# A change to a kernel

A Trainium2 kernel in Tile. Each change is traced through the code before it is run; then its result is given, and at the end why.

## The inputs

From the reference program:

~~~python
D_MODEL = 1024
BATCH = 1
SEQ = 512
DEPTH = 2
GRID_W = 64
CTX_LEN = 256
MIX_WIDTH = D_MODEL
RET_WIDTH = MIX_WIDTH // 2
POOL_WIDTH = MIX_WIDTH - RET_WIDTH
RET_HEADS = 4
RET_HEAD_DIM = RET_WIDTH // RET_HEADS
RET_CHUNK = 128
POOL_WINDOWS = (2, 4, 8, 16)
POOL_GROUPS = len(POOL_WINDOWS)
POOL_GROUP_DIM = POOL_WIDTH // POOL_GROUPS
IN_PROJ_WIDTH = 4 * RET_WIDTH + POOL_WIDTH
IN_PROJ_SPLITS = (RET_WIDTH, 2 * RET_WIDTH, 3 * RET_WIDTH, 4 * RET_WIDTH)
N_GROUPS = 4
EXPERTS_PER_GROUP = 8
N_EXPERTS = N_GROUPS * EXPERTS_PER_GROUP
TOP_K = 2
EXPERT_FF = D_MODEL // 2
MOE_BLOCK = 128
ROPE_BASE = 10000.0
NORM_EPS = 1e-6
kernel_name = "hybrid_retention_pool_hmoe_dit"
_drawn_inputs = setup_inputs
def setup_inputs(seed: int = 0) -> dict:
    key = jax.random.key(seed)
    ks = jax.random.split(key, 24)
    f32 = jnp.float32
    def nrm(k, shape, scale):
        return jax.random.normal(k, shape, f32) * scale
    gamma0 = 1.0 - 2.0 ** (-5.0 - np.arange(RET_HEADS, dtype=np.float32))
    logit0 = jnp.asarray(np.log(gamma0 / (1.0 - gamma0)), f32)
    return {
        "x": nrm(ks[0], (BATCH, SEQ, D_MODEL), 1.0),
        "c": nrm(ks[1], (BATCH, D_MODEL), 1.0),
        "ctx": nrm(ks[2], (BATCH, CTX_LEN, D_MODEL), 1.0),
        "c_ctx": nrm(ks[3], (D_MODEL,), 1.0),
        "ada_w": nrm(ks[4], (DEPTH, D_MODEL, 6 * D_MODEL), 0.5 * D_MODEL ** -0.5),
        "ada_b": nrm(ks[5], (DEPTH, 6 * D_MODEL), 0.02),
        "norm1_g": 1.0 + nrm(ks[6], (DEPTH, D_MODEL), 0.1),
        "w_in": nrm(ks[7], (DEPTH, D_MODEL, IN_PROJ_WIDTH), D_MODEL ** -0.5),
        "decay_fwd": logit0[None, :] + nrm(ks[8], (DEPTH, RET_HEADS), 0.05),
        "decay_bwd": logit0[None, :] + nrm(ks[9], (DEPTH, RET_HEADS), 0.05),
        "pool_w": nrm(ks[10], (DEPTH, POOL_GROUPS, POOL_GROUP_DIM, POOL_GROUP_DIM), POOL_GROUP_DIM ** -0.5),
        "pool_scale": 1.0 + nrm(ks[11], (DEPTH, POOL_WIDTH), 0.1),
        "w_out": nrm(ks[12], (DEPTH, MIX_WIDTH, D_MODEL), MIX_WIDTH ** -0.5),
        "norm2_g": 1.0 + nrm(ks[13], (DEPTH, D_MODEL), 0.1),
        "router_g_w": nrm(ks[14], (DEPTH, D_MODEL, N_GROUPS), D_MODEL ** -0.5),
        "router_g_b": nrm(ks[15], (DEPTH, N_GROUPS), 0.01),
        "router_e_w": nrm(ks[16], (DEPTH, D_MODEL, N_EXPERTS), D_MODEL ** -0.5),
        "router_e_b": nrm(ks[17], (DEPTH, N_EXPERTS), 0.01),
        "exp_w_gate": nrm(ks[18], (DEPTH, N_EXPERTS, D_MODEL, EXPERT_FF), D_MODEL ** -0.5),
        "exp_w_up": nrm(ks[19], (DEPTH, N_EXPERTS, D_MODEL, EXPERT_FF), D_MODEL ** -0.5),
        "exp_w_down": nrm(ks[20], (DEPTH, N_EXPERTS, EXPERT_FF, D_MODEL), EXPERT_FF ** -0.5),
        "final_norm_g": 1.0 + nrm(ks[21], (D_MODEL,), 0.1),
    }
def setup_inputs(seed=0):
    import zlib
    import numpy as np
    out = dict(_drawn_inputs(seed))
    spreads = {}
    factors = {'router_g_b': 32.017, 'router_e_b': 6.64}
    for name, (base, spread) in spreads.items():
        noise = np.random.default_rng([zlib.crc32(name.encode()), seed]).standard_normal(out[name].shape)
        drawn = base * np.exp(spread * noise) if base else spread * noise
        out[name] = __import__('jax').numpy.asarray(drawn.astype(out[name].dtype))
    for name, factor in factors.items():
        out[name] = (out[name] * factor).astype(out[name].dtype)
    return out
~~~

## The kernel

This version passes the check below. Parts that the changes do not touch are left out, as marked.

~~~python
import math
from contextlib import ExitStack
import concourse.bass as bass
import concourse.tile as tile
from concourse import mybir
from concourse._compat import with_exitstack
F32 = mybir.dt.float32
F16 = mybir.dt.float16
BF16 = mybir.dt.bfloat16
I32 = mybir.dt.int32
U32 = mybir.dt.uint32
AF = mybir.ActivationFunctionType
ALU = mybir.AluOpType
AX = mybir.AxisListType
ET = mybir.EngineType
D = 1024
NLAT = 512
NCTX = 256
DEPTH = 2
H = 4
KC = 8
NE = 32
FF = 512
CAP = 96
WS = 64.0
IWS = 1.0 / WS
VS = 1024.0
EPS = 1e-6
KSC = 128.0 ** -0.5
# ... lines 30 to 36 stand in the diff
@with_exitstack
def kernel_body(ctx: ExitStack, tc: tile.TileContext, a: dict, out: bass.AP):
    nc = tc.nc
    pc = ctx.enter_context(tc.tile_pool(name="const", bufs=1))
    pg = ctx.enter_context(tc.tile_pool(name="g", bufs=NG))
    prw = ctx.enter_context(tc.tile_pool(name="r", bufs=NR))
    pw = ctx.enter_context(tc.tile_pool(name="w", bufs=10))
    ps_ = ctx.enter_context(tc.tile_pool(name="s", bufs=6))
    pp = ctx.enter_context(tc.tile_pool(name="p", bufs=8, space=bass.MemoryType.PSUM))
    pd = ctx.enter_context(tc.tile_pool(name="d", bufs=1, space=bass.MemoryType.DRAM))
    ctx.enter_context(tc.manual_schedule())
    def G(shape, dt, name):
        return pg.tile(shape, dt, name=name, tag="G")
    def R(shape, dt, name):
        return prw.tile(shape, dt, name=name, tag="R")
    def W(shape, dt, name="wt"):
        return pw.tile(shape, dt, name=name, tag="W")
    def S(shape, dt=F32, name="st"):
        return ps_.tile(shape, dt, name=name, tag="S")
    def P(shape, name="pt"):
        return pp.tile(shape, F32, name=name, tag="P")
# ... lines 58 to 63 stand in the diff
            return ("ada", l, s, c), a["ada0"][l, c], [128, 4, 512]
        return ("ada", l, s, c), a["ada_w"][l, :, 2048:4096].rearrange("(p c) f -> p c f", c=KC)[:, c, :], [128, 2048]
    def mod_item(l, sec, q):
        return ("mod", l, sec, q), a["ada_w"][l, :, sec * D:(sec + 1) * D].rearrange(
            "(p c) f -> p c f", c=KC)[:, 2 * q:2 * q + 2, :], [128, 2, D]
    def win_item(l, g, hf):
        return ("win", l, g, hf), a["w_in"][l, g, hf * 512:(hf + 1) * 512, :].rearrange(
            "(c p) f -> p c f", p=128), [128, 4, 512]
    def wout_item(l, n, hf):
        return ("wout", l, n, hf), a["w_out"][l, hf * 512:(hf + 1) * 512, n * 512:(n + 1) * 512].rearrange(
            "(c p) f -> p c f", p=128), [128, 4, 512]
    def exp_item(l, e, m, hf):
        if m < 2:
            src = a[("exp_w_gate", "exp_w_up")[m]][l, e, hf * 512:(hf + 1) * 512, :].rearrange(
                "(p c) f -> p c f", c=4)
            return ("exp", l, e, m, hf), src, [128, 4, 512]
        src = a["exp_w_down"][l, e, hf * 256:(hf + 1) * 256, :].rearrange("(c p) f -> p c f", p=128)
        return ("exp", l, e, m, hf), src, [128, 2, 1024]
# ... lines 82 to 92 left out
    for l in range(DEPTH):
        if l:
            items += [win_item(l, g, hf) for g in (4, 0) for hf in range(2)]
        else:
            for n in (0, 1, "w0", 2, 3, "w1", 4, 5, 6, 7):
                items.append(win_item(0, 4, int(n[1])) if isinstance(n, str) else ada_item(0, 0, n))
        for n in range(20):
            mi, sub = divmod(n, 4)
            if sub < 2 and l <= mi < 4:
                items.append(win_item(l, MATS[mi + 1], sub))
            if mi == 4 and sub >= 2:
# ... lines 104 to 112 stand in the diff
        while st["nl"] < len(items) and st["nl"] - st["ng"] < st["depth"]:
            key, src, shape = items[st["nl"]]
            t = R(shape, F32, "raw")
            nc.sync.dma_start(out=t, in_=src)
            raws[key] = t
            st["nl"] += 1
    def get(*key):
        assert items[st["ng"]][0] == key, (items[st["ng"]][0], key)
        if key not in raws:
            st["depth"] = max(st["depth"], 1)
            pump()
        t = raws.pop(key)
        st["ng"] += 1
        return t
# ... lines 127 to 156 left out
    tokv = cslice(6)
# ... lines 158 to 169 left out
    A.activation(sel[:, :, 0:2], cv, AF.Silu)
    ones_c = pc.tile([128, 1], F32, name="ones_c")
    V.memset(ones_c, 1.0 / 128.0)
    mhalf = pc.tile([128, 8], F32, name="mhalf")
    V.memset(mhalf, -0.5)
    ones32 = pc.tile([128, 32], F32, name="ones32")
    V.memset(ones32, 1.0)
    ones16 = pc.tile([128, 128], F16, name="ones16")
# ... lines 178 to 184 stand in the diff
    lg = pc.tile([128, 16], F32, name="lg")
    nlg = pc.tile([128, 16], F32, name="nlg")
    lg128 = pc.tile([128, 16], F32, name="lg128")
    cdec = pc.tile([128, 16], F32, name="cdec")
    kdec = pc.tile([128, 16], F32, name="kdec")
    def decay_tables():
        lgx = pc.tile([128, 4, 16], F32, name="lgx")
        u, z, z2, acc = (lgx[:, i, :] for i in range(4))
        V.tensor_scalar(u, dec, -1.0, None, op0=ALU.mult)
        V.tensor_tensor(u, u, dec, op=ALU.max)
        A.activation(u, u, AF.Exp, scale=-1.0)
        V.tensor_scalar(z, u, 2.0, None, op0=ALU.add)
        V.reciprocal(z, z)
        V.tensor_tensor(z, z, u, op=ALU.mult)
        V.tensor_tensor(z2, z, z, op=ALU.mult)
# ... lines 200 to 205 left out
        V.tensor_tensor(acc, acc, z, op=ALU.mult)
        V.tensor_scalar(lg, dec, 0.0, None, op0=ALU.min)
        V.scalar_tensor_tensor(lg, acc, -2.0, lg, op0=ALU.mult, op1=ALU.add)
        V.tensor_scalar(nlg, lg, -1.0, None, op0=ALU.mult)
        V.tensor_scalar(lg128, lg, 128.0, None, op0=ALU.mult)
# ... lines 211 to 217 left out
    def ada_chunk(l, s, c):
# ... lines 219 to 221 left out
        pt = adaps[l, s]
        raw = get("ada", l, s, c)
# ... lines 224 to 239 left out
        V.tensor_tensor(bt, pt, bt, op=ALU.add)
# ... lines 241 to 252 left out
    def mod_chunk(l, sec, q):
        nv = 2 if l == 0 or sec < 2 else 1
        raw = get("mod", l, sec, q)
# ... lines 256 to 277 left out
    def mod_sums(keep=0):
        while len(mod_done) > keep:
            l, sec, nv = mod_done.pop(0)
# ... lines 281 to 324 left out
    def mod_rows(l, sec, nv=2, tmp_=True):
        t = (R if tmp_ else G)([128, nv, D], F32, "modrow")
        nc.scalar.dma_start(out=t, in_=modr[l][sec, 0:nv].unsqueeze(0).to_broadcast([128, nv, D]))
        return t
# ... lines 329 to 333 left out
        A.activation(sq, xin, AF.Square, accum_out=ss)
# ... lines 335 to 338 left out
        A.activation(hi, t, AF.Copy, scale=WS)
        V.scalar_tensor_tensor(lo, t, WS, hi, op0=ALU.mult, op1=ALU.subtract)
    convs = {}
    def conv_w(kind, l, g, hf):
        if hf == 0:
            convs[kind, l, g] = (G([128, KC, 512], F16, "whi"), G([128, KC, 512], F16, "wlo"))
        hi, lo = convs[kind, l, g]
        t = get(kind, l, g, hf)
        conv_half(t, hi[:, 4 * hf:4 * hf + 4, :], lo[:, 4 * hf:4 * hf + 4, :])
        pump()
    def mm3(o, lh, ll, rh, rl, first, last):
        T.matmul(o, lhsT=lh, rhs=rh, start=first, stop=False)
        T.matmul(o, lhsT=lh, rhs=rl, start=False, stop=False)
        T.matmul(o, lhsT=ll, rhs=rh, start=False, stop=last)
    def split(hi, lo, src, eng=None):
        A.activation(hi, src, AF.Copy)
        (eng or V).tensor_tensor(lo, src, hi, op=ALU.subtract)
    SEGS = ((0, 0, 4), (1, 4, 2))
    def x_transpose(xtiles, v, chunks, dst):
        nt = SEGS[v][2]
        pts = [P([128, 512], "xT") for _ in chunks]
# ... lines 360 to 363 left out
        for pt, c in zip(pts, chunks):
# ... lines 365 to 368 left out
    def mod_flush(keep=0):
        while len(mod_pend) > keep:
            lo, tmp, hi, eng = mod_pend.pop(0)
            eng.tensor_tensor(lo, tmp, hi, op=ALU.subtract)
    def modulate(l, hT, src, v, c, in_sbuf):
# ... lines 374 to 377 left out
        hi = hTh[:, c, :] if v == 0 else hTc[:, 0, c, :]
        lo = hTl[:, c, :] if v == 0 else hTc[:, 1, c, :]
        if in_sbuf:
            V.tensor_scalar(src, src, sc, sh, op0=ALU.mult, op1=ALU.add)
            A.activation(hi, src, AF.Copy)
            tmp = src
        else:
            tmp = W([128, 512], F32, "hmod")[:, :n]
# ... lines 386 to 389 left out
    def x_transpose_mod(l, xtiles, hT, v, chunks=range(KC)):
        nt = SEGS[v][2]
        gs_ = 4 if v == 0 else 2
        for c0 in chunks[::gs_]:
            pts = [P([128, 512], "xT") for _ in range(gs_)]
# ... lines 395 to 409 left out
        (eng or V).tensor_scalar(late[0], late[0], late[1], None, op0=ALU.mult)
    def proj_T(hT, wt, col, do_ctx=True, do_lat=True):
        hTh, hTl, hTc = hT
        hi, lo = wt
        sl = slice(col * 128, (col + 1) * 128)
# ... lines 415 to 424 left out
    def pool_lat(hT, wt, pls, chunks, groups=range(4)):
        hi, lo = wt
        for c in chunks:
            for g in groups:
                sl = slice(g * 128, (g + 1) * 128)
# ... lines 430 to 432 left out
        hi, lo = wt
        sl = slice(256, 384)
        for t0, nt in ((0, 4), (4, 2)):
# ... lines 436 to 468 left out
        A.activation(qf, iot, AF.Exp, scale=lg[:, kf:kf + 1], bias=lg[:, kf:kf + 1])
        A.activation(qb, iot, AF.Exp, scale=nlg[:, kb:kb + 1], bias=lg128[:, kb:kb + 1])
        V.tensor_tensor(dm, dm, ident, op=ALU.add)
# ... lines 472 to 476 left out
        for t0, nt in ((0, 4), (4, 2)):
# ... lines 478 to 489 left out
        for dst, k_, t in ((pA[:, 0], f, 4), (pA[:, 1], b, 5), (pA[:, 2], f, 5), (pA[:, 3], b, 4),
                           (pB[:, 0], f, 0), (pC[:, 0], b, 3), (pB[:, 1], f, 1), (pC[:, 1], b, 2),
                           (pB[:, 2], f, 2), (pC[:, 2], b, 1)):
            T.matmul(dst, lhsT=k_[:, t, :], rhs=vt[:, t, :], start=True, stop=True)
        V.tensor_copy(sg_[:, 0:2], pA[:, 0:2])
        add = [(pA[:, 2], pA[:, 3])] + [(pB[:, i], pC[:, i]) for i in range(3)]
# ... lines 496 to 500 left out
    def ret_scores(job):
# ... lines 502 to 504 left out
        for t0, nt in job["segs"]:
            pst = P([128, 4, 128], "pS")
            for i in range(nt):
                sl = slice((t0 + i) * 128, (t0 + i + 1) * 128)
# ... lines 509 to 512 left out
        for d, t0, nt in ((0, 0, 4), (1, 0, 4), (0, 5, 1), (1, 4, 1)):
            if t0 >= 4 and len(job["segs"]) < 2:
                continue
            sl = slice(t0 * 128, (t0 + nt) * 128)
            Q.tensor_tensor(r3(rt1[:, d, sl]), r3(qt[:, sl]), dtb[:, 1 + d:2 + d].to_broadcast([128, nt, 128]),
                            op=ALU.mult)
    def ret_o(job):
        vt, gt, rt1, sg_ = job["vt"], job["gt"], job["rt1"], job["st"]
        job["sq"], job["og"] = [], []
        for (t0, nt), sw in zip(job["segs"], job["sw"]):
            po = P([128, 512], "po")
            for i in range(nt):
                t = t0 + i
                sl = slice(t * 128, (t + 1) * 128)
# ... lines 527 to 541 left out
    def ret_mean(job):
        job["rs"] = []
        pm = P([128, 512], "pm")
        for (t0, nt), sq in zip(job["segs"], job["sq"]):
# ... lines 546 to 548 left out
        nt = sum(n for _, n in job["segs"])
        rs = S([128, 6], F32, "rs4")
# ... lines 551 to 553 left out
    def ret_out(job):
        rs = job["rs"]
        for (t0, nt), og in zip(job["segs"], job["og"]):
# ... lines 557 to 563 left out
    def pool_front(l, g, pl, pcx):
        w = WINS[g]
        nt = 808 if pcx is not None else 528
# ... lines 567 to 580 left out
        lo_, hi_ = 1, nt
        k_ = 2
        while k_ < w:
            d = k_ // 2
            lo_, hi_ = lo_ + d, hi_ - d
# ... lines 586 to 597 left out
    def pool_mm(pf, mix, pwt):
        l, g, cur, streams = pf
        for o, n, _, t0 in streams:
            pq = P([128, 512], "pq")
            T.matmul(pq[:, :n], lhsT=pwt[:, g, :], rhs=cur[:, o:o + n], start=True, stop=True)
            tmp = W([128, 512], F32, "pqs")
# ... lines 604 to 682 left out
    def out_and_route(l, mix, job, nt):
        mh, ml, mc = mix
        nv = 2 if nt > 4 else 1
        wts = [convs.pop(("wout", l, 0))]
        rt = Route(l, nt)
        h2 = []
# ... lines 689 to 712 left out
        def resid(i, n, eng):
# ... lines 714 to 716 left out
            tmp = W([128, 512], F32, "ytmp")
            V.tensor_tensor(tmp, pyt, rows[0][:, v, n * 512:(n + 1) * 512], op=ALU.mult)
            eng.tensor_tensor(xx[:, n * 512:(n + 1) * 512], xx[:, n * 512:(n + 1) * 512], tmp, op=ALU.add)
        def norm2(i, last):
# ... lines 721 to 723 left out
            if i % 2 == 0:
                h2.append(G([128, 2, 2, D], F16, f"h2_{i // 2}"))
            ht = h2[i // 2]
            for n in range(2):
                sl = slice(n * 512, (n + 1) * 512)
                hf_ = W([128, 512], F32, "h2f")
                xs_ = xx[:, sl].rearrange("q (p c) -> q c p", c=4)
# ... lines 731 to 737 stand in the diff
                    V.scalar_tensor_tensor(hv, xs_, ss, rows[1 + v][:, 1, sl].rearrange("q (c p) -> q c p", c=4),
                                           op0=ALU.mult, op1=ALU.mult)
                    (V if last else Q).tensor_tensor(hf_, hf_, rows[1 + v][:, 0, sl], op=ALU.add)
                hi, lo = ht[:, 0, i % 2, sl], ht[:, 1, i % 2, sl]
                A.activation(hi, hf_, AF.Copy)
# ... lines 743 to 748 stand in the diff
            nc.scalar.dma_start(out=xs[l][i * 128:(i + 1) * 128, :], in_=xx)
        def rt_tr(i, qs):
            for q in qs:
                pt = P([128, 4, 128], "h2p")
                for m in range(4):
                    c = 4 * q + m
                    T.transpose(pt[:, m, :], XS[i // 2][:, i % 2, c * 128:(c + 1) * 128], ident)
                hb = W([128, 512], F32, "h2T")
                A.copy(hb, pt.rearrange("p m n -> p (m n)"))
# ... lines 758 to 772 left out
        lows = []
# ... lines 774 to 825 left out
        for i in range(nt):
# ... lines 827 to 847 left out
            elif i:
                rt_mm(i - 1, lastt)
                if not lastt:
                    rt.choose(i - 1)
            if lastt:
                y_mm(i, 1, (4, 5), False)
                rt_tr(i, (0,))
                y_mm(i, 1, (6, 7), True)
            else:
                y_mm(i, 1, parts[1][1], True)
# ... lines 858 to 863 stand in the diff
                rt_logits(i - 1)
                rt.choose(i - 1)
                break
            square(i)
            if i == 0:
                conv_e(l, 0, 0, 1)
            if i >= nt - 3:
                conv_e(l, 0, 1, i - (nt - 3))
            if i % 2 == 0 and i and nt > i + 2:
                load_x(i // 2 + 1)
        st["depth"] = NR
# ... lines 875 to 880 stand in the diff
        pe = W([128, nt, CAP], F16, "pe")
        rt.choose(i, [lambda j=j: make_sel(pe, rt.posm[:, :, 0:1], (j,), V) for j in range(i)])
        g0 = gather_first(h2, pe, nt, range(2))
        low = norm2(i, True)
# ... lines 885 to 890 stand in the diff
    class Route:
        def __init__(self, l, nt):
            self.nt = nt
            self.tmp = G([128, nt, 232], F32, "rtmp")
            self.L = self.tmp[:, :, 0:40]
            V.memset(self.L[:, :, 36:40], -1e30)
            self.ix = W([128, nt, 16], U32, "rix")
            self.oh = W([128, nt, 32], F16, "roh")
# ... lines 899 to 904 stand in the diff
            g8, e8, em, pen, o1 = t[:, 40:48], t[:, 48:56], t[:, 56:88], t[:, 88:120], t[:, 120:152]
            gf, ef = t[:, 216:217], t[:, 217:219]
            between = list(between)
            def gap():
                if between:
                    between.pop(0)()
# ... lines 911 to 924 left out
            V.tensor_scalar(o1, iot32, ef[:, 0:1], None, op0=ALU.is_equal)
            V.scalar_tensor_tensor(self.oh[:, i], iot32, ef[:, 1:2], o1, op0=ALU.is_equal, op1=ALU.add)
        def positions(self, i0, i1):
            nt, oh = i1 - i0, self.oh
            pos = P([128, 512], "pos")[:, 0:nt * 32].rearrange("p (t e) -> p t e", e=32)
            for i in range(i0, i1):
                for j in range(i + 1):
# ... lines 932 to 937 stand in the diff
            gs, w1, w2, ex = (tmp[:, :, 220 + i] for i in range(4))
            def bc(x, n=32):
                return x.unsqueeze(2).to_broadcast([128, nt, n])
            V.tensor_tensor(g0, self.L[:, :, 32:36], bc(tmp[:, :, 40], 4), op=ALU.subtract)
# ... lines 942 to 948 stand in the diff
            V.reciprocal(gs, gs)
# ... lines 950 to 963 stand in the diff
            for j in range(nt):
                T.matmul(cnt, lhsT=ones16, rhs=self.oh[:, j, :], start=(j == 0), stop=(j == nt - 1))
            ov = self.ov
            nb, cu, cv_ = ov[:, 0], ov[:, 1], ov[:, 2]
            V.tensor_copy(cv_, cnt)
            V.tensor_scalar(nb, cv_, float(CAP), None, op0=ALU.is_gt)
            m = 2
            while m * CAP < nt * 128:
                V.scalar_tensor_tensor(nb, cv_, float(m * CAP), nb, op0=ALU.is_gt, op1=ALU.add)
                m += 1
            src, dst = nb, cu
            for k_ in (1, 2, 4, 8, 16):
                V.tensor_copy(dst[:, 0:k_], src[:, 0:k_])
                V.tensor_tensor(dst[:, k_:], src[:, k_:], src[:, 0:32 - k_], op=ALU.add)
                src, dst = dst, (cv_ if dst is cu else cu)
            self.nb, self.cum = nb, src
            V.tensor_copy(self.novi, src[0:1, 31:32])
    def make_sel(dst, posb, tiles, eng=None):
        for i in tiles:
            (eng or Q).tensor_scalar(dst[:, i, :], iot1, posb[:, i, :], None, op0=ALU.is_equal)
    def gather_mm(h2, pe, nt, tiles, pts):
        for k, pt in pts:
            q, r = divmod(k, 2)
            for m in range(4):
                c = 4 * q + m
                for i in tiles:
                    T.matmul(pt[:, m, :], lhsT=h2[i // 2][:, r, i % 2, c * 128:(c + 1) * 128],
                             rhs=pe[:, i, :], start=False, stop=(i == nt - 1 and m == 3))
# ... lines 992 to 999 stand in the diff
        gather_mm(h2, pe, nt, (nt - 1,), pts)
        xh = W([128, KC, CAP], F16, "xh")
        xl = W([128, KC, CAP], F16, "xl")
# ... lines 1003 to 1023 stand in the diff
        for i in range(nt):
            T.matmul(pv[0:CAP, 0:4], lhsT=pe[:, i, :], rhs=v4e(i), start=(i == 0), stop=(i == nt - 1))
        sv = S([128, 8], F32, "sv")
        si = S([128, 1], I32, "si")
        V.tensor_copy(sv[0:CAP, 0:1], pv[0:CAP, 0:1])
        V.tensor_reduce(sv[0:CAP, 1:2], pv[0:CAP, 1:4], axis=AX.X, op=ALU.add)
# ... lines 1030 to 1038 stand in the diff
        xh, xl = xe
        for f in range(4):
            sl = slice(f * 128, (f + 1) * 128)
            for c in range(KC):
                mm3(out_ps[:, f, :], hi[:, c, sl], lo[:, c, sl], xh[:, c, :], xl[:, c, :], c == 0, c == KC - 1)
    def act_gate(pg_):
# ... lines 1045 to 1077 stand in the diff
            yn = yt[0:CAP, n * 512:(n + 1) * 512]
            eng.tensor_tensor(yn, yn, gs[n], op=ALU.mult)
# ... lines 1080 to 1091 stand in the diff
        hi, lo = convs[l, e, m]
        t = get("exp", l, e, m, hf)
        k_ = 4 if m < 2 else 2
        conv_half(t, hi[:, k_ * hf:k_ * hf + k_, :], lo[:, k_ * hf:k_ * hf + k_, :])
        pump()
    def conv_hi(l, e, m, hf):
        k_ = 4 if m < 2 else 2
        sl = slice(k_ * hf, k_ * hf + k_)
        hi, lo = convs[l, e, m]
        t = get("exp", l, e, m, hf)
        A.activation(hi[:, sl, :], t, AF.Copy, scale=WS)
        return lo[:, sl, :], t, hi[:, sl, :]
    def conv_lo(low):
        lo, t, hi = low
        V.scalar_tensor_tensor(lo, t, WS, hi, op0=ALU.mult, op1=ALU.subtract)
        pump()
# ... lines 1108 to 1123 stand in the diff
            nov = vals[0]
            bc = pc.tile([128, 6], F32, name=f"bc{l}")
            eix = pc.tile([1, 1], I32, name=f"eix{l}")
            V.memset(bc[:, 0:1], -1.0)
            with tc.If(nov > 0):
                with tc.For_i(0, nov) as _i:
                    V.tensor_scalar(bc[:, 0:1], bc[:, 0:1], 1.0, None, op0=ALU.add)
                    cmp, eq = rt.ov[:, 3], rt.ov[:, 4]
                    V.tensor_scalar(cmp, rt.cum, bc[:, 0:1], None, op0=ALU.is_le)
# ... lines 1133 to 1145 left out
                    pb, vf = wt[:, 256:256 + nt].unsqueeze(2), wt[:, 264:264 + nt]
                    V.tensor_tensor(pm, posm, eqb, op=ALU.mult)
                    V.tensor_reduce(pb[:, :, 0], pm, axis=AX.X, op=ALU.add)
                    V.tensor_scalar(pb[:, :, 0], pb[:, :, 0], bc[:, 3:4], None, op0=ALU.subtract)
                    vb = W([128, nt, 4], F16, "vb2")
                    for q in range(4):
                        V.tensor_tensor(pm, v4[:, :, :, q], eqb, op=ALU.mult)
                        V.tensor_reduce(vf, pm, axis=AX.X, op=ALU.add)
# ... lines 1154 to 1161 stand in the diff
                        hi, lo = (w.rearrange("p (c n) -> p c n", c=KC if m < 2 else 4) for w in wb)
                        nm = ("exp_w_gate", "exp_w_up", "exp_w_down")[m]
                        rr, k_ = (512, 4) if m < 2 else (256, 2)
                        for hf in range(2):
                            raw = rawb.rearrange("p (c n) -> p c n", c=k_)
                            nc.sync.dma_start(out=raw, in_=a[nm][l, bass.ds(ev, 1), hf * rr:(hf + 1) * rr, :].rearrange(
                                "a (p c) f -> p (a c) f" if m < 2 else "a (c p) f -> p (a c) f", p=128))
                            conv_half(raw, hi[:, k_ * hf:k_ * hf + k_, :], lo[:, k_ * hf:k_ * hf + k_, :])
                        return hi, lo
                    pgt = P([128, 4, CAP], "pgate")
                    gate_up(weights(0), xe, pgt)
# ... lines 1173 to 1184 stand in the diff
            for i in range(4):
                eng.dma_start(out=xl[i // 2][:, i % 2, :], in_=xs[l][i * 128:(i + 1) * 128, :])
        def sel_transposed(pe):
            pt = P([128, 512], "pst")
            for i in range(4):
                T.matmul(pt[0:CAP, i * 128:(i + 1) * 128], lhsT=pe[:, i, :], rhs=ident16, start=True, stop=True)
# ... lines 1191 to 1206 stand in the diff
        def add_last(selT, yh):
            for i in range(4):
                for n in range(2):
                    sl = slice(n * 512, (n + 1) * 512)
                    pt = P([128, 512], "pcm")
                    for r in range(2):
                        T.matmul(pt, lhsT=selT[0:CAP, i * 128:(i + 1) * 128], rhs=yh[0:CAP, r, sl],
                                 start=(r == 0), stop=(r == 1))
# ... lines 1215 to 1279 stand in the diff
    pump()
    dtabs = decay_tables()
    next(dtabs)
    norm_in_place(xt)
    V.tensor_scalar(iot1, iot[:, 0:CAP], 1.0, None, op0=ALU.add)
    V.tensor_scalar(tri16, dtab, 0.0, None, op0=ALU.is_gt)
    V.tensor_copy(ident16, ident)
    V.tensor_scalar(dpos, dtab, 0.0, None, op0=ALU.max)
# ... lines 1288 to 1301 left out
    raw = get("win", 0, 4, 0)
# ... lines 1303 to 1343 left out
    h2, rt, pe0 = out_and_route(0, mix, job, 6)
# ... lines 1345 to 1352 left out
    for hf in range(2):
# ... lines 1354 to 1360 left out
    h2, rt, pe0 = out_and_route(1, mix, job, 4)
# ... lines 1362 to 1365 left out
    xl = moe(1, h2, rt, pe0, 4, load_fg)
# ... lines 1367 to 1375 left out
def _constants(np):
# ... lines 1377 to 1398 left out
    tokv = (np.arange(6)[None, :] * 128 + p[:, None] + 1).astype(f)
# ... lines 1400 to 1406 left out
def _arrays(inputs):
# ... lines 1408 to 1413 left out
    gn = g["norm1_g"].reshape(DEPTH, 1, KC, 128)
# ... lines 1415 to 1452 left out
~~~

## The check

Each version is built for the chip and then run in the instruction-level simulator with its race detector on. The run must end, and the outputs must be finite and agree with the reference within bounds. A version can fail by a data race, a semaphore race, a deadlock, NaN or inf, wrong values, a read of memory that it has not written, or a refusal by the build. The simulator fills memory that was never written with NaN and refuses most reads of bytes that still belong to an earlier tile. Tile gives a tile its slot at its first write; tiles of one tag take their slots in the order in which the code first writes them, while other ready work may be reordered; a deadlock over slots is found when the kernel is built.

## Change 1, to the kernel above

~~~diff
--- before.py
+++ after.py
@@ -30,7 +30,6 @@
 WINS = (2, 4, 8, 16)
 NG = 14
 NR = 7
-EARLY_UP = 28
 CF0 = 522
 ADA_PE = [0, 1, 2, 3, 4, 4, 6, 6, 8, 8, 10, 12, 12, 14, 16, 18]
 ADA_DVE = [5, 7, 9, 11, 13, 15, 17, 18]
@@ -58,6 +57,7 @@
     V, A, Q, T = nc.vector, nc.scalar, nc.gpsimd, nc.tensor
     modr = [pd.tile([6, 2, D], F32, name=f"modr{l}") for l in range(DEPTH)]
     xs = [pd.tile([6 * 128, D], F32, name=f"xs{l}") for l in range(DEPTH)]
+    hs = [pd.tile([(6 - 2 * l) * 128, 2 * D], F16, name=f"hs{l}") for l in range(DEPTH)]
     items = []
     def ada_item(l, s, c):
         if s == 0:
@@ -104,9 +104,10 @@
                 items.append(wout_item(l, 0, sub - 2))
             items += ada_plan[l][n]
         items += [wout_item(l, 1, 0), wout_item(l, 1, 1)]
-        ex = [exp_item(l, e, m, hf) for e in range(NE) for m in range(3) for hf in range(2)]
-        items += ex[:2]
-        items += ex[2:]
+        order = [(0, 0), (0, 1), (0, 2), (1, 0), (1, 1)]
+        for e in range(1, NE):
+            order += [(e + 1, 0), (e, 2), (e + 1, 1)] if e + 1 < NE else [(e, 2)]
+        items += [exp_item(l, e, m, hf) for e, m in order for hf in range(2)]
     st = {"nl": 0, "ng": 0, "depth": 4}
     raws = {}
     def pump():
@@ -178,7 +179,7 @@
     V.memset(ones16, 1.0)
     tri16 = pc.tile([128, 128], F16, name="tri16")
     ident16 = pc.tile([128, 128], F16, name="ident16")
-    zero16 = pc.tile([1, 4 * CAP], F16, name="zero16")
+    zero16 = pc.tile([1, 128], F16, name="zero16")
     V.memset(zero16, 0.0)
     dpos = pc.tile([128, 128], F32, name="dpos")
     dneg = pc.tile([128, 128], F32, name="dneg")
@@ -731,7 +732,9 @@
                 hv = hf_.rearrange("q (c p) -> q c p", c=4)
                 if last and n == 0:
                     A.activation(hv, xs_, AF.Copy, scale=ss)
-                    lows.append(conv_hi(l, 0, 2, 1))
+                    natives[l, 0] = get("exp", l, 0, 2, 1)
+                    new_conv(l, 1, 0)
+                    lows.append(conv_hi(l, 1, 0, 0))
                     Q.tensor_tensor(hf_, hf_, rows[1 + v][:, 1, sl], op=ALU.mult)
                     Q.tensor_tensor(hf_, hf_, rows[1 + v][:, 0, sl], op=ALU.add)
                 else:
@@ -743,6 +746,9 @@
                 if last and n:
                     return lambda: V.tensor_tensor(lo, hf_, hi, op=ALU.subtract)
                 Q.tensor_tensor(lo, hf_, hi, op=ALU.subtract)
+        def store_rows(i):
+            nc.sync.dma_start(out=hs[l][i * 128:(i + 1) * 128, :].rearrange("p (r d) -> p r d", r=2),
+                              in_=h2[i // 2][:, :, i % 2, :])
         def square(i):
             xx = XS[i // 2][:, i % 2, :]
             ssx[i] = rms(xx)
@@ -858,6 +864,8 @@
             if i == 1:
                 rt_mm(0)
                 rt.choose(0)
+            if i > 1:
+                store_rows(i - 2)
             resid(i, 1, V)
             if lastt:
                 rt_tr(i, (1,))
@@ -875,6 +883,7 @@
         pump()
         i = nt - 1
         square(i)
+        store_rows(i - 1)
         rt_mm(i, True)
         rt.positions(0, i)
         rt_logits(i)
@@ -885,6 +894,7 @@
         rt.positions(i, nt)
         make_sel(pe, rt.posm[:, :, 0:1], (i,), V)
         low()
+        store_rows(i)
         g0 += gather_first(h2, pe, nt, range(2, 4))
         conv_lo(lows.pop())
         return h2, rt, (pe, g0)
@@ -899,6 +909,8 @@
             self.v4 = pc.tile([128, nt, 32, 4], F16, name=f"rv{l}", tag="rv")
             self.posm = pc.tile([128, nt, 32], F32, name=f"rp{l}", tag="rp")
             self.ov = pc.tile([128, 6, 32], F32, name=f"ov{l}", tag="ov")
+            self.si = pc.tile([128, 32], I32, name=f"si{l}", tag="si")
+            self.sv = pc.tile([128, 2, 32], F32, name=f"sv{l}", tag="sv")
             self.novi = pc.tile([1, 1], I32, name=f"nov{l}")
         def choose(self, i, between=()):
             t, L, ix = self.tmp[:, i], self.L[:, i], self.ix[:, i]
@@ -932,6 +944,37 @@
                     T.matmul(pos[:, i - i0, :], lhsT=(tri16 if j == i else ones16), rhs=oh[:, j, :],
                              start=(j == 0), stop=(j == i))
             V.scalar_tensor_tensor(self.posm[:, i0:i1], pos, 1.0, oh[:, i0:i1], op0=ALU.add, op1=ALU.mult)
+        def slots(self):
+            nt, tmp, oh = self.nt, self.tmp, self.oh
+            o1, o2, t1 = tmp[:, :, 120:152], tmp[:, :, 152:184], tmp[:, :, 184:216]
+            ps = tmp[:, :, 224:226]
+            tv = tokv[:, 0:nt].unsqueeze(2).to_broadcast([128, nt, 32])
+            rs = W([128, 2, nt, 32], F16, "rtok")
+            V.tensor_tensor(o2, oh, o1, op=ALU.subtract)
+            self.ph = []
+            for k, o in enumerate((o1, o2)):
+                V.tensor_tensor(t1, self.posm, o, op=ALU.mult)
+                V.tensor_reduce(ps[:, :, k], t1, axis=AX.X, op=ALU.add)
+                V.tensor_tensor(rs[:, k], o, tv, op=ALU.mult)
+                ph = W([128, nt, CAP], F16, "ph")
+                make_sel(ph, ps[:, :, k:k + 1], range(nt), V)
+                self.ph.append(ph)
+            pt = self.table([rs[:, k] for k in range(2)], 32)
+            t = W([128, 32], F32, "tok")[0:CAP]
+            V.tensor_copy(t, pt)
+            dead = W([128, 32], F32, "dead")[0:CAP]
+            V.tensor_scalar(dead, t, 0.5, 8192.0, op0=ALU.is_lt, op1=ALU.mult)
+            V.scalar_tensor_tensor(self.si[0:CAP], t, -1.0, dead, op0=ALU.add, op1=ALU.add)
+            if nt > 4:
+                V.tensor_scalar(self.sv[0:CAP, 1], t, NLAT + 0.5, None, op0=ALU.is_gt)
+        def table(self, rs, n):
+            nt = self.nt
+            pt = P([128, 512], "ptab")[0:CAP, 0:n]
+            for k in range(2):
+                for i in range(nt):
+                    T.matmul(pt, lhsT=self.ph[k][:, i, :], rhs=rs[k][:, i],
+                             start=(k == i == 0), stop=(k == 1 and i == nt - 1))
+            return pt
         def values(self):
             nt, tmp, oh, v4 = self.nt, self.tmp, self.oh, self.v4
             g0, o1, o2, tv = tmp[:, :, 56:60], tmp[:, :, 120:152], tmp[:, :, 152:184], tmp[:, :, 184:216]
@@ -942,7 +985,6 @@
             V.tensor_tensor(ex, tmp[:, :, 49], tmp[:, :, 48], op=ALU.subtract)
             A.activation(g0, g0, AF.Exp)
             A.activation(ex, ex, AF.Exp)
-            V.tensor_tensor(o2, oh, o1, op=ALU.subtract)
             V.tensor_tensor(v4[:, :, :, 0], oh, bc(tokv[:, 0:nt]), op=ALU.mult)
             V.tensor_reduce(gs, g0, axis=AX.X, op=ALU.add)
             V.tensor_scalar(w1, ex, 1.0, None, op0=ALU.add)
@@ -950,14 +992,22 @@
             V.reciprocal(w1, w1)
             V.tensor_tensor(w1, w1, gs, op=ALU.mult)
             V.tensor_tensor(w2, w1, ex, op=ALU.mult)
-            V.tensor_tensor(o1, o1, bc(w1), op=ALU.mult)
-            V.tensor_tensor(o2, o2, bc(w2), op=ALU.mult)
-            V.tensor_tensor(tv, o1, o2, op=ALU.add)
-            V.tensor_scalar(tv, tv, VS, None, op0=ALU.mult)
-            for q in range(1, 4):
-                V.tensor_copy(v4[:, :, :, q], tv)
-                if q < 3:
-                    V.tensor_tensor(tv, tv, v4[:, :, :, q], op=ALU.subtract)
+            rs = []
+            for k, (o, w) in enumerate(((o1, w1), (o2, w2))):
+                V.scalar_tensor_tensor(tv, o, VS, bc(w), op0=ALU.mult, op1=ALU.mult)
+                rs.append(W([128, nt, 3, 32], F16, "rwt"))
+                for q in range(3):
+                    V.tensor_copy(rs[k][:, :, q], tv)
+                    if q < 2:
+                        V.tensor_tensor(tv, tv, rs[k][:, :, q], op=ALU.subtract)
+            for q in range(3):
+                V.tensor_tensor(v4[:, :, :, q + 1], rs[0][:, :, q], rs[1][:, :, q], op=ALU.add)
+            pt = self.table(rs, 96)
+            t = W([128, 96], F32, "tw")[0:CAP]
+            V.tensor_copy(t, pt)
+            V.tensor_tensor(t[:, 0:32], t[:, 0:32], t[:, 32:64], op=ALU.add)
+            V.tensor_tensor(t[:, 0:32], t[:, 0:32], t[:, 64:96], op=ALU.add)
+            V.tensor_scalar(self.sv[0:CAP, 0], t[:, 0:32], IWS / VS, None, op0=ALU.mult)
         def overflow(self):
             nt = self.nt
             cnt = P([128, 512], "cnt")[:, 0:32]
@@ -992,8 +1042,8 @@
     def gather_first(h2, pe, nt, ks):
         pts = [(k, P([128, 4, CAP], "pgx")) for k in ks]
         for _, pt in pts:
-            T.matmul(pt.rearrange("p m n -> p (m n)"), lhsT=zero16[0:1, 0:128], rhs=zero16[0:1, 0:4 * CAP],
-                     start=True, stop=False)
+            T.matmul(pt.rearrange("p m n -> p (m n)"), lhsT=zero16,
+                     rhs=ident16[0:1].unsqueeze(1).to_broadcast([1, 3, 128]), start=True, stop=False)
         gather_mm(h2, pe, nt, range(nt - 1), pts)
         return pts
     def gather_last(h2, pe, nt, pts):
@@ -1003,21 +1053,25 @@
         for k, pt in pts:
             A.copy((xl if k % 2 else xh)[:, 4 * (k // 2):4 * (k // 2) + 4, :], pt)
         return xh, xl
-    def gather(h2, pe, nt):
+    def fetch(l, xg, si):
+        Q.indirect_dma_start(
+            out=xg[0:CAP], out_offset=None, in_=hs[l],
+            in_offset=bass.IndirectOffsetOnAxis(ap=si, axis=0), bounds_check=(6 - 2 * l) * 128 - 1,
+            oob_is_err=False)
+    def turn(xg):
+        out = []
+        for r in range(2):
+            pt = pp.tile([128, KC, CAP], F16, name="pgx", tag="P")
+            for c in range(KC):
+                o = r * D + c * 128
+                T.transpose(pt[:, c, :], xg[0:CAP, o:o + 128], ident16[0:CAP, 0:CAP])
+            out.append(pt)
+        return out
+    def turned(pts):
         xh = W([128, KC, CAP], F16, "xh")
         xl = W([128, KC, CAP], F16, "xl")
-        for q in range(2):
-            for r, dst in ((0, xh), (1, xl)):
-                pt = P([128, 4, CAP], "pgx")
-                for m in range(4):
-                    c = 4 * q + m
-                    for i in range(nt):
-                        T.matmul(pt[:, m, :], lhsT=h2[i // 2][:, r, i % 2, c * 128:(c + 1) * 128],
-                                 rhs=pe[:, i, :], start=(i == 0), stop=(i == nt - 1))
-                if r == 0:
-                    A.copy(dst[:, 4 * q:4 * q + 4, :], pt)
-                else:
-                    V.tensor_copy(dst[:, 4 * q:4 * q + 4, :], pt)
+        V.tensor_copy(xh, pts[0])
+        A.copy(xl, pts[1])
         return xh, xl
     def slot_vals(pe, v4e, nt):
         pv = P([128, 512], "psv")
@@ -1030,9 +1084,7 @@
         V.tensor_scalar(sv[0:CAP, 1:2], sv[0:CAP, 1:2], IWS / VS, None, op0=ALU.mult)
         V.tensor_scalar(sv[0:CAP, 2:3], sv[0:CAP, 0:1], 0.5, 8192.0, op0=ALU.is_lt, op1=ALU.mult)
         V.scalar_tensor_tensor(si[0:CAP], sv[0:CAP, 0:1], -1.0, sv[0:CAP, 2:3], op0=ALU.add, op1=ALU.add)
-        if nt > 4:
-            V.tensor_scalar(sv[0:CAP, 4:5], sv[0:CAP, 0:1], NLAT + 0.5, None, op0=ALU.is_lt)
-            V.tensor_scalar(sv[0:CAP, 5:6], sv[0:CAP, 0:1], NLAT + 0.5, None, op0=ALU.is_gt)
+        V.tensor_scalar(sv[0:CAP, 3:4], sv[0:CAP, 0:1], NLAT + 0.5, None, op0=ALU.is_gt)
         return sv, si
     def gate_up(w, xe, out_ps):
         hi, lo = w
@@ -1045,33 +1097,32 @@
         sg = W([128, 4, CAP], F32, "sg")
         A.activation(sg, pg_, AF.Silu, scale=IWS)
         return sg
-    def act_up(pu, sg):
-        V.scalar_tensor_tensor(sg, pu, IWS, sg, op0=ALU.mult, op1=ALU.mult)
-        at = W([128, 2, 4, CAP], F16, "at")
-        A.copy(at[:, 0], sg)
-        V.tensor_tensor(at[:, 1], sg, at[:, 0], op=ALU.subtract)
+    def act_mult(pu, sg):
+        V.scalar_tensor_tensor(sg[:, 0:2], pu[:, 0:2], IWS, sg[:, 0:2], op0=ALU.mult, op1=ALU.mult)
+        V.tensor_tensor(sg[:, 2:4], pu[:, 2:4], sg[:, 2:4], op=ALU.mult)
+    def act_split(sg):
+        at = W([128, 2, 2, CAP], F16, "at")
+        A.copy(at[:, 0], sg[:, 0:2])
+        V.tensor_tensor(at[:, 1], sg[:, 0:2], at[:, 0], op=ALU.subtract)
         return at
-    def down(w, at, sv, yt):
+    def down_mm(w, raw, at, sg, n):
         hi, lo = w
-        for n in range(2):
-            pt = P([128, 512], "pdn")
-            for f in range(4):
-                mm3(pt[0:CAP, :], at[:, 0, f, :], at[:, 1, f, :], hi[:, f, n * 512:(n + 1) * 512],
-                    lo[:, f, n * 512:(n + 1) * 512], f == 0, f == 3)
-            A.activation(yt[0:CAP, n * 512:(n + 1) * 512], pt[0:CAP, :], AF.Copy, scale=sv[0:CAP, 1:2])
-    def gate_rows(yg, sv, g2r, nv):
+        sl = slice(n * 512, (n + 1) * 512)
+        pt = P([128, 512], "pdn")
+        for f in range(2):
+            mm3(pt[0:CAP, :], at[:, 0, f, :], at[:, 1, f, :], hi[:, f, sl], lo[:, f, sl], f == 0, False)
+        for f in range(2, 4):
+            T.matmul(pt[0:CAP, :], lhsT=sg[:, f, :], rhs=raw[:, f - 2, sl], start=False, stop=(f == 3))
+        return pt
+    def down_out(pt, wcol, yt, n):
+        A.activation(yt[0:CAP, n * 512:(n + 1) * 512], pt[0:CAP, :], AF.Copy, scale=wcol)
+    def gate_rows(yg, ctx, g2r, nv):
         if nv == 1:
             return [g2r[0:CAP, 0, n * 512:(n + 1) * 512] for n in range(2)]
-        gs = []
-        gc = W([128, 512], F32, "gc")[0:CAP, :]
-        for n in range(2):
-            sl = slice(n * 512, (n + 1) * 512)
-            gn = yg[0:CAP, 1, sl]
-            Q.tensor_tensor(gn, g2r[0:CAP, 0, sl], sv[0:CAP, 4:5].to_broadcast([CAP, 512]), op=ALU.mult)
-            Q.tensor_tensor(gc, g2r[0:CAP, 1, sl], sv[0:CAP, 5:6].to_broadcast([CAP, 512]), op=ALU.mult)
-            Q.tensor_tensor(gn, gn, gc, op=ALU.add)
-            gs.append(gn)
-        return gs
+        gn = yg[0:CAP, 1, :]
+        Q.tensor_scalar(gn, g2r[0:CAP, 1, :], ctx, None, op0=ALU.mult)
+        Q.tensor_tensor(gn, gn, g2r[0:CAP, 0, :], op=ALU.add)
+        return [gn[:, n * 512:(n + 1) * 512] for n in range(2)]
     def scatter(l, yg, si, gs, eng):
         yt = yg[:, 0, :]
         for n in range(2):
@@ -1080,12 +1131,16 @@
         scatter_rows(l, yg, si)
     def scatter_rows(l, yg, si):
         Q.indirect_dma_start(
-            out=xs[l], out_offset=bass.IndirectOffsetOnAxis(ap=si[0:CAP, :1], axis=0),
+            out=xs[l], out_offset=bass.IndirectOffsetOnAxis(ap=si, axis=0),
             in_=yg[0:CAP, 0, :], in_offset=None, bounds_check=6 * 128 - 1, oob_is_err=False,
             compute_op=ALU.add)
+    natives = {}
     def new_conv(l, e, m):
-        shp = [128, KC, 512] if m < 2 else [128, 4, 1024]
-        convs[l, e, m] = (G(shp, F16, "whi"), G(shp, F16, "wlo"))
+        if m == 2:
+            t = G([128, 2, 2, 1024], F16, "wd")
+            convs[l, e, m] = (t[:, 0], t[:, 1])
+            return
+        convs[l, e, m] = (G([128, KC, 512], F16, "whi"), G([128, KC, 512], F16, "wlo"))
     def conv_e(l, e, m, hf):
         if hf == 0:
             new_conv(l, e, m)
@@ -1108,16 +1163,6 @@
     def moe(l, h2, rt, pe0, nt, post_load=None):
         nv = 2 if nt > 4 else 1
         posm, v4 = rt.posm, rt.v4
-        pes = {}
-        def prep(e):
-            pe = W([128, nt, CAP], F16, "pe")
-            make_sel(pe, posm[:, :, e:e + 1], range(nt))
-            pes[e] = pe
-        def front_x(e):
-            return gather(h2, pes[e], nt)
-        def front_v(e):
-            pe = pes.pop(e)
-            return slot_vals(pe, lambda i: v4[:, i, e, :], nt)
         def overflow_blocks():
             _, vals = nc.values_load_multi_w_load_instructions(
                 rt.novi[0:1, 0:1], engines=mybir.ALL_ENGINES, min_val=0, max_val=16)
@@ -1154,8 +1199,9 @@
                         V.tensor_copy(vb[:, :, q], vf)
                     pe = W([128, nt, CAP], F16, "pe")
                     make_sel(pe, pb, range(nt))
-                    xe = gather(h2, pe, nt)
                     sv, si = slot_vals(pe, lambda i: vb[:, i, :], nt)
+                    fetch(l, xg[:, 0], si[0:CAP, :1])
+                    xe = turned(turn(xg[:, 0]))
                     rawb = R([128, 2048], F32, "raw")
                     wb = [G([128, 4096], F16, n) for n in ("whi", "wlo")]
                     def weights(m):
@@ -1173,12 +1219,20 @@
                     sg = act_gate(pgt)
                     put = P([128, 4, CAP], "pup")
                     gate_up(weights(1), xe, put)
-                    at = act_up(put, sg)
-                    wd = weights(2)
+                    act_mult(put, sg)
+                    V.tensor_scalar(sg[:, 2:4], sg[:, 2:4], IWS, None, op0=ALU.mult)
+                    at = W([128, 2, 4, CAP], F16, "atf")
+                    split(at[:, 0], at[:, 1], sg)
+                    hi, lo = weights(2)
                     yg = G([128, 2, D], F32, "ye")
-                    gs = gate_rows(yg, sv, g2r, nv)
-                    down(wd, at, sv, yg[:, 0, :])
-                    scatter(l, yg, si, gs, V)
+                    gs = gate_rows(yg, sv[0:CAP, 3:4], g2r, nv)
+                    for n in range(2):
+                        pt = P([128, 512], "pdn")
+                        sl = slice(n * 512, (n + 1) * 512)
+                        for f in range(4):
+                            mm3(pt[0:CAP, :], at[:, 0, f, :], at[:, 1, f, :], hi[:, f, sl], lo[:, f, sl], f == 0, f == 3)
+                        down_out(pt, sv[0:CAP, 1:2], yg[:, 0, :], n)
+                    scatter(l, yg, si[0:CAP, :1], gs, V)
                 load_latent(nc.gpsimd)
         xl = []
         def load_latent(eng=nc.sync):
@@ -1191,16 +1245,13 @@
             t = W([128, 512], F16, "selT")
             A.copy(t[0:CAP], pt[0:CAP])
             return t
-        def last_down(w, at):
-            hi, lo = w
+        def last_down(w, raw, at, sg, yg, e, gs):
             yh = G([128, 2, D], F16, "yh")
             for n in range(2):
-                pt = P([128, 512], "pdn")
                 sl = slice(n * 512, (n + 1) * 512)
-                for f in range(4):
-                    mm3(pt[0:CAP, :], at[:, 0, f, :], at[:, 1, f, :], hi[:, f, sl], lo[:, f, sl], f == 0, f == 3)
+                pt = down_mm(w, raw, at, sg, n)
                 yn = yg[0:CAP, 0, sl]
-                V.scalar_tensor_tensor(yn, pt[0:CAP, :], sv[0:CAP, 1:2], gs[n], op0=ALU.mult, op1=ALU.mult)
+                V.scalar_tensor_tensor(yn, pt[0:CAP, :], rt.sv[0:CAP, 0, e:e + 1], gs[n], op0=ALU.mult, op1=ALU.mult)
                 A.activation(yh[0:CAP, 0, sl], yn, AF.Copy)
                 (V if n else Q).tensor_tensor(yh[0:CAP, 1, sl], yn, yh[0:CAP, 0, sl], op=ALU.subtract)
             return yh
@@ -1215,65 +1266,135 @@
                     xx = xl[i // 2][:, i % 2, sl]
                     V.tensor_tensor(xx, pt, xx, op=ALU.add)
         st["depth"] = NR
-        pes[0], g0 = pe0
-        xe = gather_last(h2, pes[0], nt, g0)
+        lows = []
+        def hi_(e, m, hf):
+            if hf == 0:
+                new_conv(l, e, m)
+            lows.append(conv_hi(l, e, m, hf))
+        def lo_():
+            conv_lo(lows.pop(0))
+        def native(e):
+            natives[l, e] = get("exp", l, e, 2, 1)
+        def weight(e):
+            return rt.sv[0:CAP, 0, e:e + 1]
+        def slot(e):
+            return rt.si[0:CAP, e:e + 1]
+        def rows_of(e):
+            yg = G([128, 2, D], F32, "ye")
+            return yg, gate_rows(yg, rt.sv[0:CAP, 1, e:e + 1], g2r, nv)
+        xg = G([128, 2, 2 * D], F16, "xg")
+        Q.memset(xg[0:CAP].bitcast(F32), 0.0)
+        pe, g0 = pe0
+        xe = gather_last(h2, pe, nt, g0)
+        pgt = P([128, 4, CAP], "pgate")
+        gate_up(convs.pop((l, 0, 0)), xe, pgt)
+        rt.slots()
+        for e in (1, 2):
+            fetch(l, xg[:, e % 2], slot(e))
+        hi_(1, 0, 1)
+        sg = act_gate(pgt)
+        g2r = mod_rows(l, 3, nv, False)
+        if nv == 2:
+            Q.tensor_tensor(g2r[:, 1, :], g2r[:, 1, :], g2r[:, 0, :], op=ALU.subtract)
+        put = P([128, 4, CAP], "pup")
+        gate_up(convs.pop((l, 0, 1)), xe, put)
+        lo_()
+        hi_(1, 1, 0)
+        act_mult(put, sg)
+        at = act_split(sg)
+        lo_()
         rt.values()
-        g2r = mod_rows(l, 3, nv, False)
-        sv = None
-        for e in range(NE):
-            nx = e + 1 < NE
-            early = e >= EARLY_UP
+        hi_(1, 1, 1)
+        yg, gs = rows_of(0)
+        w, raw = convs.pop((l, 0, 2)), natives.pop((l, 0))
+        xt_ = turn(xg[:, 1])
+        for n in range(2):
+            pt = down_mm(w, raw, at, sg, n)
+            if n == 0:
+                xe = turned(xt_)
+            down_out(pt, weight(0), yg[:, 0, :], n)
+        lo_()
+        scatter(l, yg, slot(0), gs, Q)
+        pgt = P([128, 4, CAP], "pgate")
+        gate_up(convs.pop((l, 1, 0)), xe, pgt)
+        hi_(2, 0, 0)
+        sg = act_gate(pgt)
+        lo_()
+        hi_(2, 0, 1)
+        xt_ = turn(xg[:, 0])
+        xn = turned(xt_)
+        lo_()
+        hi_(1, 2, 0)
+        native(1)
+        lo_()
+        put = P([128, 4, CAP], "pup")
+        gate_up(convs.pop((l, 1, 1)), xe, put)
+        hi_(2, 1, 0)
+        lo_()
+        hi_(2, 1, 1)
+        for e in (3, 4):
+            fetch(l, xg[:, e % 2], slot(e))
+        xe = xn
+        pes = None
+        for e in range(1, NE):
+            nx, nx2 = e + 1 < NE, e + 2 < NE
+            act_mult(put, sg)
+            at = act_split(sg)
+            if lows:
+                lo_()
+            sgd = sg
+            w, raw = convs.pop((l, e, 2)), natives.pop((l, e))
+            yg, gs = rows_of(e)
             if e == NE - 2:
-                st["depth"] = NR - 1
-            if nx:
-                prep(e + 1)
-            yg = G([128, 2, D], F32, "ye")
-            if sv is not None:
-                gs = gate_rows(yg, sv, g2r, nv)
+                st["depth"] = NR - 2
+            if e == NE - 4:
+                pes = W([128, nt, CAP], F16, "pe")
+                make_sel(pes, posm[:, :, NE - 1:NE], range(4))
+            if not nx:
+                break
             pgt = P([128, 4, CAP], "pgate")
-            gate_up(convs.pop((l, e, 0)), xe, pgt)
+            gate_up(convs.pop((l, e + 1, 0)), xe, pgt)
+            if nx2:
+                for hf in range(2):
+                    hi_(e + 2, 0, hf)
+                    lo_()
             sg = act_gate(pgt)
-            if nx:
-                conv_e(l, e + 1, 0, 0)
-                if not early:
-                    conv_e(l, e + 1, 0, 1)
-            put = P([128, 4, CAP], "pup")
-            gate_up(convs.pop((l, e, 1)), xe, put)
-            at = act_up(put, sg)
-            if sv is None:
-                sv, si = front_v(e)
-                gs = gate_rows(yg, sv, g2r, nv)
-            if nx:
-                conv_e(l, e + 1, *((0, 1) if early else (1, 0)))
-                xe = front_x(e + 1)
-                if early:
-                    conv_e(l, e + 1, 1, 0)
-                conv_e(l, e + 1, 1, 1)
+            hi_(e + 1, 2, 0)
+            native(e + 1)
+            lo_()
+            pt = down_mm(w, raw, at, sgd, 0)
+            down_out(pt, weight(e), yg[:, 0, :], 0)
+            if nx2:
+                hi_(e + 2, 1, 0)
+            pt = down_mm(w, raw, at, sgd, 1)
+            down_out(pt, weight(e), yg[:, 0, :], 1)
+            scatter(l, yg, slot(e), gs, Q)
+            if nx2:
+                xn = turned(turn(xg[:, e % 2]))
+                lo_()
+                hi_(e + 2, 1, 1)
+                if e + 4 < NE:
+                    fetch(l, xg[:, e % 2], slot(e + 4))
             else:
-                overflow_blocks()
-                if l == 0:
-                    st["depth"] = 4
-                    conv_w("win", 1, 4, 0)
-                    conv_w("win", 1, 4, 1)
-                yh = last_down(convs.pop((l, e, 2)), at)
-                if l == 0:
-                    scatter_rows(l, yg, si)
-                add_last(selT, yh)
-                break
-            down(convs.pop((l, e, 2)), at, sv, yg[:, 0, :])
-            scatter(l, yg, si, gs, Q)
-            if e == NE - 2:
                 xl += [G([128, 2, D], F32, "xl") for _ in range(2)]
                 load_latent()
-                selT = sel_transposed(pes[e + 1])
+                selT = sel_transposed(pes)
                 if post_load:
                     post_load()
-            if nx:
-                sv, si = front_v(e + 1)
-                conv_e(l, e + 1, 2, 0)
-                conv_e(l, e + 1, 2, 1)
+            put = P([128, 4, CAP], "pup")
+            gate_up(convs.pop((l, e + 1, 1)), xe, put)
+            xe = xn
             if e == 8:
                 rt.overflow()
+        overflow_blocks()
+        if l == 0:
+            st["depth"] = 4
+            conv_w("win", 1, 4, 0)
+            conv_w("win", 1, 4, 1)
+        yh = last_down(w, raw, at, sgd, yg, NE - 1, gs)
+        if l == 0:
+            scatter_rows(l, yg, slot(NE - 1))
+        add_last(selT, yh)
         return xl
     iot1 = pc.tile([128, CAP], F16, name="iot1")
     st["depth"] = NR
~~~

### Trace

1. The diff, hunk by hunk.
   - `EARLY_UP` goes; DRAM tiles `hs[l]` come, 768 rows for l=0 and 512 for l=1.
   - The expert item order changes.
   - `zero16` shrinks to [1,128].
   - `norm2` takes `natives[l, 0]` and starts converting (1,0); `store_rows` writes `hs`.
   - `Route` gains `si`, `sv`, `slots`, `table`; `values` is rewritten.
   - The gather by matmul becomes `fetch`, `turn`, `turned`.
   - The down projection is half split F16, half native F32; `gate_rows` uses a difference row.
   - m=2 weights take one G tile; the overflow body and main loop are rewritten, with depth `NR - 2`.

2. Item order against `get`, which asserts. The list runs (0,0) (0,1) (0,2) (1,0) (1,1), then (2,0) (1,2) (2,1), then (3,0) (2,2) (3,1).
   - `norm2` gets (0,2,1), then (1,0,0). `moe` gets (1,0,1), (1,1,0), (1,1,1), (2,0,0), (2,0,1), (1,2,0), (1,2,1), (2,1,0), (2,1,1).
   - Trip e=1: (3,0), (2,2), (3,1). Trip 29: (31,0), (30,2), (31,1). Trip 30: (31,2,0), then native (31,2,1).
   - That matches `[(e, 2)]` for e=31. The get of (0,2,0) is in omitted lines and its place in the list is unchanged.

3. Is any low half missing when a matmul reads it? `hi_(2,1,1)` is left open before the loop; `if lows: lo_()` closes it at trip 1, before `gate_up(convs.pop((l, e + 1, 1)))`. In a middle trip `hi_(e + 2, 1, 1)` closes at the next trip's top. (1,0,0) closes with `conv_lo(lows.pop())` in `out_and_route`. At e=30, (31,2,0) closes with the `lo_()` after `native`.

4. R slots, seven. A native raw is held past its `get`, so a pump can request an eighth live tile. Can that cycle? Native e is last read by `down_mm(w, raw, at, sgd, 1)` of trip e. Before it, the code needs (e+2,0,0), (e+2,0,1), (e+1,2,0), (e+1,2,1) and (e+2,1,0). Two natives leave five slots, loads come in order, and conversions free them; the surplus load only waits. Nothing before that down matmul needs the surplus load.
   At the end, seven are pending when the depth becomes 5; two gets leave five. Five, native 31 and `rawb` make seven inside the `If`. It fits exactly.

5. G slots, 14 of 8192 bytes. `xg` is 2·2048·2 = 8192 bytes, and `wd` is 2·2·1024·2 = 8192. At the end of routing: h2 3, rtmp 1, XS 1, convs 2+2+1+2 = 12. In `moe`, `xg` and `g2r` make 14, and h2 is freed after `gather_last` and the row stores. Steady trip: `g2r`, `xg`, two `ye`, and convs (e,2) 1, (e+1,0) 2, (e+1,1) 2, (e+2,0) 2, (e+1,2) 1, (e+2,1) 2 = 10, giving 14 even if all overlapped.

6. W slots, ten. In `slots`: roh, xh, xl, rtok, two ph, tok, dead = 8, with sg 9. In `values`: roh, two ph, sg, at, two rwt, tw = 8. Overflow: outside sg, at, selT = 3; inside about wt, vb, pe, xh, xl, sg, atf = 7, so ten. It fits without relying on reuse.

7. Are all `hs` rows written before a fetch? Loop trips 2..5 store 0..3, then `store_rows(i - 1)` stores 4 and `store_rows(i)` stores 5 after `low()`; for nt=4, rows 0,1 then 2,3. The view `h2[i // 2][:, :, i % 2, :]` is [128,2,1024], matching "(r d)". A later DMA needs the earlier one's completion semaphore, as the Trainium skill's DMA page states; `hs` is a pool tile, so that wait is generated. The stores sit on sync behind raw loads waiting for `rows` slots, but those slots free through `resid` and `norm2`, which need no store.

8. Dead slots. A dead slot gets index 0 − 1 + 8192 = 8191, above bounds 767 or 511, so the row of `xg` is not written. Would it be NaN? `Q.memset(xg[0:CAP].bitcast(F32), 0.0)` covers both halves for 96 partitions before the first fetch; afterwards stale rows are finite. Their weight is 0 and the scatter skips them; `selT` has a zero there for expert 31. Harmless.

9. Parity of `xg`. Expert 1 goes to half 1, 2 to half 0, then 3 and 4 after both turns. Trip 1 turns half 1 (expert 3), then fetches 5 into it. Trip 27 fetches 31; trip 29 turns it. `xe = xn` comes after `gate_up` of (e+1,1), so trip e uses expert e+1's rows both times.

10. `turn`: the tile is 8·96·2 = 1536 bytes, one bank; each transpose writes 96 F16 elements at offsets of 192 bytes. The PSUM page of the Trainium skill says 2-byte transposes write pairs as words, right for unit step, even length and a 4-byte start. All three hold, and input and output are both F16. Nothing accumulates there.

11. `slots`: `ps` takes columns 224:226, clear of 216:219 and 220..223, within 232. `ph[k]` selects the k-th choice's position, `rs[:, k]` is nonzero only at that expert, so the table gives the token number, at most 768, exact in F16. Accumulation starts only at `k == i == 0`. `o2` is computed here, before `values`, and `values` no longer overwrites `o1`.
   In `values` the three parts per choice are summed 0:32, 32:64, 64:96 and scaled by `IWS / VS`. `v4` adds disjoint entries, so it is exact. `sv[:, 1]` is unwritten in layer 1, but `nv == 1` returns before reading it.

12. Shapes: `table` writes [96,96] from a moving operand [128,3,32], and the zeroing matmul writes 384 columns from [1,3,128]. The element counts are equal. Would the builder want equal ranks? The Trainium skill does not say; this stays a small risk. `ident16` is finite and copied from `ident` in the prologue, so 0·value is 0.

13. Scaling of the down projection. f=0,1: `sg` is h and weights carry WS. f=2,3: `pu[:, 2:4]` keeps WS and `raw` is unscaled. Both give WS·y, removed by `IWS` in the weight. Raw rows hf=1 are chunks 2 and 3, read as `f - 2`. F32 pairs with F32; start is set only at f==0 and stop at f==3. The overflow path multiplies `sg[:, 2:4]` by `IWS` and converts all four chunks, also consistent.

14. `gate_rows`: ctx·(g1−g0)+g0, with the difference made once after `mod_rows`. All operands are SBUF on GpSimd. Overflow passes `sv[0:CAP, 3:4]`, written by the changed `slot_vals`. `slot(e)` is a [96,1] column as the offset.

15. Weighing. No certain fault was found. The riskiest new access is the fetch that skips rows of `xg`, closed by the memset. The remaining risks are the native raws against R slots, closed by the count at depth `NR - 2`, and operand rank in the two matmuls. The forecast is that the version will pass.

Verdict before the run: it passes the check (chance of passing: 80 in 100).

### Result

The version passed the check. It also gave the right result on a Trainium2 chip.

## Why change 1 passed

A near version deadlocked:

~~~text
DeadlockException: Deadlock detected!
Tile raw_12552 (needed by I-12553, InstDMACopy from kernel.py::117) is waiting for a slot of tag 'R' of pool 'r' (bufs=7); all of that tag's slots are held by raw_12271, raw_12275, raw_12282, raw_12284, raw_12337, raw_12443, raw_12550.
If the tiles on a line above must be live at the same time, raise bufs= for their tag or give some of them another tag.
  line 1568, in kernel: with tile.TileContext(nc) as tc:
~~~

From that version to this one:

~~~diff
--- before.py
+++ after.py
@@ -58,5 +58,5 @@
     modr = [pd.tile([6, 2, D], F32, name=f"modr{l}") for l in range(DEPTH)]
     xs = [pd.tile([6 * 128, D], F32, name=f"xs{l}") for l in range(DEPTH)]
-    hs = [pd.tile([6 * 128, 2 * D], F16, name=f"hs{l}") for l in range(DEPTH)]
+    hs = [pd.tile([(6 - 2 * l) * 128, 2 * D], F16, name=f"hs{l}") for l in range(DEPTH)]
     items = []
     def ada_item(l, s, c):
@@ -1057,5 +1057,6 @@
         Q.indirect_dma_start(
             out=xg[0:CAP], out_offset=None, in_=hs[l],
-            in_offset=bass.IndirectOffsetOnAxis(ap=si, axis=0), bounds_check=6 * 128 - 1, oob_is_err=False)
+            in_offset=bass.IndirectOffsetOnAxis(ap=si, axis=0), bounds_check=(6 - 2 * l) * 128 - 1,
+            oob_is_err=False)
     def turn(xg):
         out = []
@@ -1345,4 +1346,6 @@
             w, raw = convs.pop((l, e, 2)), natives.pop((l, e))
             yg, gs = rows_of(e)
+            if e == NE - 2:
+                st["depth"] = NR - 2
             if e == NE - 4:
                 pes = W([128, nt, CAP], F16, "pe")
@@ -1374,5 +1377,4 @@
                     fetch(l, xg[:, e % 2], slot(e + 4))
             else:
-                st["depth"] = NR - 1
                 xl += [G([128, 2, D], F32, "xl") for _ in range(2)]
                 load_latent()
~~~

The tightest place is tag `R` at the end of layer 0. `rawb` must get a slot inside the `If`, while native 31 lives until `last_down` and the prefetched tiles are read only after the `If`.

At the top of trip 30, `lo_()` pumps to 7 pending. Then `if e == NE - 2:` sets `st["depth"] = NR - 2`, which is 5. The gets of (31,2,0) and (31,2,1) leave 5 pending, and the next pump requests nothing. Native 30 ends with its down matmul. So 5 + native 31 + `rawb` = 7 = `NR`.

The near version still has depth 7 at those gets, so `lo_()` requests two more loads. Its `st["depth"] = NR - 1` comes later and withdraws nothing.

The message names a load from `kernel.py::117`, not `rawb`, as the waiter. Likely the seven holders are native 31, five older pending tiles and raw_12550, with raw_12552 the second load of that pump. Its slot could come only from native 31 or a layer 1 tile, both read after the `If`, where `rawb` queues behind it. The slot order comes from the checker's rules and the tile counts from the code. The `hs` sizes and bounds do not bear on this.

The trace in hindsight. The forecast was right. Step 4 decided it: "seven are pending when the depth becomes 5; two gets leave five", then seven with native 31 and `rawb`. That recounts correctly for layer 0; in layer 1 no items follow.

Step 4 undercounts in "a pump can request an eighth live tile": after `native(e + 1)` and `lo_()`, 7 pending plus 2 natives make 9, so two loads wait. The next get is already loaded, so its conclusion stands.

The pass settles the rank doubt of step 12 and the slot fits of steps 5 and 6. Step 6 rested on "about" seven tiles inside the `If`, some in left-out lines. Step 2 leaned on a left-out get of (0,2,0), and step 5 on the left-out `XS`.

To carry over. When a prefetched raw tile stays live past its get and a later block takes a tile of the same tag, count pending loads plus held tiles plus that tile against `bufs`. Check also that the depth is lowered before the last pump that could overfill, since lowering it later withdraws no request.
